# A change to a kernel

A Trainium2 kernel in Tile. Each change is traced through the code before it is run; then its result is given, and at the end why.

## The inputs

From the reference program:

~~~python
D_MODEL = 1024
BATCH = 1
SEQ = 256
DEPTH = 1
ATT_Q_HEADS = 8
ATT_KV_HEADS = 2
ATT_HEAD_DIM = 64
WINDOW = 128
ATT_BLOCK = 128
GLA_HEADS = 4
GLA_DK = 64
GLA_DV = 128
GLA_GATE_RANK = 16
GLA_GATE_NORMALIZER = 16.0
GLA_CHUNK = 64
N_EXPERTS = 32
TOP_K = 4
D_EXPERT = 1024
SWIGLU_LIMIT = 7.0
SWIGLU_ALPHA = 1.702
MOE_BLOCK = 128
NORM_EPS = 1e-6
ATT_WIDTH = ATT_Q_HEADS * ATT_HEAD_DIM
ATT_KV_WIDTH = ATT_KV_HEADS * ATT_HEAD_DIM
GLA_K_WIDTH = GLA_HEADS * GLA_DK
GLA_V_WIDTH = GLA_HEADS * GLA_DV
MIX_WIDTH = ATT_WIDTH + GLA_V_WIDTH
IN_SPLITS = (ATT_WIDTH, ATT_KV_WIDTH, ATT_KV_WIDTH, GLA_K_WIDTH, GLA_K_WIDTH, GLA_V_WIDTH, GLA_V_WIDTH, GLA_GATE_RANK)
IN_WIDTH = 2 * ATT_WIDTH + 2 * ATT_KV_WIDTH + 2 * GLA_K_WIDTH + 2 * GLA_V_WIDTH + GLA_GATE_RANK - ATT_WIDTH
D_FF = 2816
A_HEADS = 8
A_HEAD_DIM = 64
A_WIDTH = A_HEADS * A_HEAD_DIM
MOBA_BLOCK = 256
MOBA_TOPK = 3
Q_CHUNK = 64
G_GROUPS = 8
G_CHUNK = 128
G_WIDTH = 512
G_GROUP_DIM = G_WIDTH // G_GROUPS
def setup_inputs(seed=0):
    out = dict(first_inputs(seed))
    for name, value in second_inputs(seed + 1).items():
        if name != "x":
            out[name + "_2"] = value
    return out
def setup_inputs(seed=0):
    import zlib
    import numpy as np
    out = dict(_drawn_inputs(seed))
    spreads = {}
    factors = {'g_post_mix': 4.626,
     'g_post_ffn': 8.0,
     'g_gla_norm': 2.715,
     'sinks': 4.359,
     'b_router': 3.606,
     'b_mlp1': 7.807,
     'b_mlp2': 8.0,
     'ffn1_norm_2': 2.792,
     'mix_norm_2': 2.812,
     'gmlp_ln_g_2': 8.0,
     'gmlp_ln_b_2': 45.82,
     'gmlp_b_s_2': 3.798,
     'b_gate_2': 8.0,
     'ffn2_norm_2': 3.149}
    for name, (base, spread) in spreads.items():
        noise = np.random.default_rng([zlib.crc32(name.encode()), seed]).standard_normal(out[name].shape)
        drawn = base * np.exp(spread * noise) if base else spread * noise
        out[name] = __import__('jax').numpy.asarray(drawn.astype(out[name].dtype))
    for name, factor in factors.items():
        out[name] = (out[name] * factor).astype(out[name].dtype)
    return out
~~~

## The kernel

This version passes the check below. Parts that the changes do not touch are left out, as marked.

~~~python
from contextlib import ExitStack
import numpy as np
import concourse.bass as bass
import concourse.tile as tile
from concourse import mybir
from concourse.bass import ds
from concourse._compat import with_exitstack
F32 = mybir.dt.float32
F32R = mybir.dt.float32r
BF16 = mybir.dt.bfloat16
I32 = mybir.dt.int32
U32 = mybir.dt.uint32
AF = mybir.ActivationFunctionType
OP = mybir.AluOpType
AX = mybir.AxisListType
ET = mybir.EngineType
T = 256
D = 1024
KD = D // 128
NE = 32
CAP = 64
FF = 2816
NF = FF // 128
EPS = 1e-6
NEG = -3.0e38
# ... lines 26 to 33 stand in the diff
    nc = tc.nc
    dbg = dbg or {}
    def dump(name, ap):
        if name in dbg:
            nc.gpsimd.dma_start(dbg[name], ap)
    const = ctx.enter_context(tc.tile_pool(name="const", bufs=1))
    xpool = ctx.enter_context(tc.tile_pool(name="xres", bufs=2))
    ring = ctx.enter_context(tc.tile_pool(name="ring", bufs=1))
    rst = ctx.enter_context(ExitStack())
    mconst = rst.enter_context(tc.tile_pool(name="mconst", bufs=1))
    b13 = mconst.tile([128, 2 * D], BF16, name="b13")
    oh3 = mconst.tile([128, NE], BF16, name="oh3")
    b2 = mconst.tile([32, D], F32, name="b2")
    psA = ctx.enter_context(tc.tile_pool(name="psA", bufs=4, space=bass.MemoryType.PSUM))
    psW = ctx.enter_context(tc.tile_pool(name="psW", bufs=4, space=bass.MemoryType.PSUM))
    ctx.enter_context(tc.manual_schedule())
    def acc(name):
        return psA.tile([128, 512], F32, name=name, tag="acc")
    def wps(name):
        return psW.tile([128, 512], F32, name=name, tag="w")
    chunks = []
    state = {"loaded": 0}
    slots = [(ring, "chunk", NA, 10 ** 9)] * NA
    slot_of = {}
    tiles = {}
    where = {}
    def add(key, *parts):
        where[key] = len(chunks)
        chunks.append(parts)
    def load_more():
        while state["loaded"] < len(chunks) and slots:
            i = state["loaded"]
            s = slots.pop(0)
            if i >= s[3]:
# ... lines 68 to 71 left out
            for view, src in chunks[i]:
                nc.sync.dma_start(view(t), src)
            state["loaded"] += 1
    def raw(key):
        return tiles[where[key]]
    def done(key):
        slots.append(slot_of[where[key]])
        load_more()
# ... lines 80 to 103 left out
    for e in range(n_experts):
        for k in range(KD):
            add(("m1", e, k), (flat(2048), I["w_mlp1"][0, e, k * 128:(k + 1) * 128, :]))
        for k in range(4):
            add(("m2", e, k), (cols(2, 1024), I["w_mlp2"][0, e, k * 256:(k + 1) * 256, :]
# ... lines 109 to 128 left out
    x_tok = xpool.tile([128, 2, D], F32, name="x_tok", tag="x")
# ... lines 130 to 135 left out
    for name, n in names:
        row[name] = r
        src = I[name] if len(I[name].shape) == 1 else I[name][0]
        nc.scalar.dma_start(vecs[r:r + n, :], src.rearrange("(c p) -> c p", p=128))
# ... lines 140 to 144 left out
    def bcast(name, n, src):
        t = const.tile([128, n], F32, name=name)
        nc.scalar.dma_start(t, bass.AP(tensor=src.tensor, offset=src.offset, ap=[[0, 128], [1, n]]))
# ... lines 148 to 159 left out
    ident = const.tile([128, 128], F32, name="ident")
# ... lines 161 to 166 left out
    nc.vector.memset(avg, 1.0 / D)
    pat = [[1, 128]]
    nc.gpsimd.affine_select(ident, ones, pat, OP.is_equal, 0.0, base=0, channel_multiplier=-1)
    nc.gpsimd.affine_select(upper, ones, pat, OP.is_ge, 0.0, base=0, channel_multiplier=-1)
    nc.gpsimd.affine_select(strict, ones, pat, OP.is_gt, 0.0, base=0, channel_multiplier=-1)
# ... lines 172 to 176 left out
    for q in range(4):
        nc.vector.tensor_copy(fold[32 * q:32 * q + 32, :], ident[0:32, 0:32])
# ... lines 179 to 198 left out
    slot1 = iota("slot1", CAP, 1)
# ... lines 200 to 202 left out
    def transpose(dst, src):
        nc.tensor.transpose(dst, src, ident)
    def split(pool, src, shape, name, tag, bufs, hi_view=None):
        hi = pool.tile(shape, F32R, name=name + "h", tag=tag + "h", bufs=bufs)
        lo = pool.tile(shape, F32R, name=name + "l", tag=tag + "l", bufs=bufs)
        nc.scalar.activation(hi, src, AF.Copy)
        nc.vector.tensor_tensor(lo, src, hi.bitcast(F32), op=OP.subtract)
        return hi, lo
    def mm3(ps, wl, xl, nk, first=True, k0=0):
        (wh, wo), (xh, xo) = wl, xl
        for k in range(nk):
            for a, b in ((wh(k), xh[:, k0 + k, :]), (wh(k), xo[:, k0 + k, :]), (wo(k), xh[:, k0 + k, :])):
                nc.tensor.matmul(ps, a, b, start=first, stop=False, skip_group_check=True)
# ... lines 216 to 227 left out
    class Rstd:
# ... lines 229 to 231 left out
        def add(self, c, square):
            if self.p is None:
                self.p = self.ps("st")
            g = c % 4
            nc.tensor.matmul(self.p[32 * g:32 * g + 32, :T], avg[:, 0:32], square, start=(c < 4), stop=(c >= 4),
                             tile_position=(0, 32 * g), skip_group_check=True)
        def tokens(self):
# ... lines 239 to 242 left out
            for b in range(2):
                nc.tensor.matmul(q[:, b:b + 1], part[:, b * 128:(b + 1) * 128], over32[:, 0:1], start=(b == 0),
                                 stop=(b == 1), skip_group_check=True)
# ... lines 246 to 249 left out
        def rows(self):
            u = self.ps("st3")
            for b in range(2):
                nc.tensor.matmul(u[:, b * 128:(b + 1) * 128], self.y[:, b:b + 1].to_broadcast([128, 128]), ident,
                                 start=(b == 0), stop=(b == 1), skip_group_check=True)
            return u[:, :T]
    def gain_split(pool, x, gain):
        hi = pool.tile([128, KD, T], F32R, name="nhi", tag="nhi", bufs=1)
        lo = pool.tile([128, KD, T], F32R, name="nlo", tag="nlo", bufs=1)
        for c in range(KD):
            nc.scalar.activation(hi[:, c, :], x[:, c, :], AF.Copy, scale=gain(c))
# ... lines 261 to 263 left out
    def rstd_of(pool, x):
# ... lines 265 to 272 left out
        nc.vector.tensor_copy(rs, st.rows())
        return rs
    def down3(banks, w, xh, xl, first):
        wh, wl = w
        for c in range(KD):
# ... lines 278 to 280 left out
            for a, b in ((wh[:, cs], xh), (wh[:, cs], xl), (wl[:, cs], xh)):
                nc.tensor.matmul(o, a, b, start=f, stop=False, skip_group_check=True)
# ... lines 283 to 286 left out
    class Attention:
# ... lines 288 to 291 left out
        def scores(self, i):
            pool, qT, kT, mask = self.pool, self.qT, self.kT(i), self.mask
            ps = [wps("sc0"), wps("sc1")]
            for s in range(2):
                r = slice(64 * s, 64 * s + 64)
                nc.tensor.matmul(ps[s][:, 128:384], qT[r, i, 128:256], kT[r, :], start=True, stop=False,
                                 skip_group_check=True)
                nc.tensor.matmul(ps[s][:, 0:128], qT[r, i, 0:128], kT[r, 0:128], start=False, stop=True,
                                 skip_group_check=True)
# ... lines 301 to 307 left out
            if self.sink is not None:
                sb = self.sink[:, None, 2 * i:2 * i + 2].to_broadcast([128, 2, 2])
# ... lines 310 to 313 left out
            for h in range(2):
                for b, sl in ((0, slice(0, 128)), (1, slice(128, 384))):
                    nc.scalar.activation(S[:, h, sl], S[:, h, sl], AF.Exp, bias=nm[:, b, h:h + 1],
                                         accum_out=l[:, b, h:h + 1])
            if self.sink is not None:
                nc.vector.tensor_tensor(l, l, es, op=OP.add)
            nc.vector.reciprocal(rl, l)
            for b, sl in ((0, slice(0, 128)), (1, slice(128, 384))):
                n = sl.stop - sl.start
                nc.vector.tensor_tensor(S[:, :, sl], S[:, :, sl], rl[:, b, :][:, :, None].to_broadcast([128, 2, n]),
                                        op=OP.mult)
        def values(self, i):
            S = self.S.pop(i)
            PT = self.pool.tile([128, 2, 3, 128], F32, name="PT", tag="PT", bufs=1)
            for h in range(2):
# ... lines 329 to 331 left out
                nc.scalar.activation(PT[:, h], pt[:, :384].rearrange("p (s q) -> p s q", s=3), AF.Copy)
            po = wps("pvo")
            for b in range(2):
                for s in range(2):
# ... lines 336 to 338 left out
                    if b == 0:
                        nc.tensor.matmul(o[:, 0:256], v, PT[:, s, 0:2, :], start=True, stop=False, skip_group_check=True)
                    else:
                        nc.tensor.matmul(o[:, 128:256], v, PT[:, s, 2, :], start=False, stop=True,
                                         skip_group_check=True)
            nc.scalar.activation(self.hi[:, i, :], po[:, :T], AF.Copy)
            nc.vector.tensor_tensor(self.lo[:, i, :], po[:, :T], self.hi[:, i, :].bitcast(F32), op=OP.subtract)
    class Units:
        def __init__(self, pool, bufs, ahead):
            self.pool, self.bufs, self.ahead = pool, bufs, ahead
            self.items, self.got, self.next = [], {}, 0
        def plan(self, key, view, last, spec=None):
            self.items.append((key, view, last, spec))
        def emit_to(self, n):
            while self.next < min(n, len(self.items)):
                key, view, last, spec = self.items[self.next]
                src = view(raw(key))
                hi = self.pool.tile([128, 1024], F32R, name="uh", tag="uh", bufs=self.bufs)
                lo = self.pool.tile([128, 1024], F32R, name="ul", tag="ul", bufs=self.bufs)
                vh, vl = (hi, lo) if spec is None else (spec(hi), spec(lo))
                nc.scalar.activation(vh, src, AF.Copy)
                nc.vector.tensor_tensor(vl, src, vh.bitcast(F32), op=OP.subtract)
                self.got[self.next] = (hi, lo)
                self.next += 1
                if last:
                    done(key)
        def get(self, i):
            self.emit_to(i + 1 + self.ahead)
# ... lines 367 to 372 left out
    modT = const.tile([128, 48], F32, name="modT")
# ... lines 374 to 379 left out
    def twice(j):
        return lambda t: t.rearrange("p (k n) -> p k n", n=256)[:, :, j * 64:(j + 1) * 64][:, :, None, :] \
            .to_broadcast([128, KD, 2, 64])
# ... lines 383 to 386 left out
    with ExitStack() as ph:
        P = ph.enter_context(tc.tile_pool(name="pre", bufs=1, side="right"))
# ... lines 389 to 401 left out
        nc.tensor.transpose(p[:, 128:160], cvec, ident[0:32, 0:32])
# ... lines 403 to 419 left out
        def modulate(i, ks):
            if 0 in ks:
                modp[i] = acc("modp")
            p = modp[i]
            for k in ks:
                w = raw(("ada", i, k))
# ... lines 426 to 428 left out
                done(("ada", i, k))
        def modulated(i):
# ... lines 431 to 436 left out
            nc.vector.tensor_tensor(modT[:, 16 * i:16 * i + 16].rearrange("p (g b) -> p b g", g=4),
# ... lines 438 to 446 left out
        rs = st.rows()
        xn = sq
        for c in range(0, KD, 2):
            nc.vector.tensor_tensor(xn[:, c:c + 2, :], xT[:, c:c + 2, :], rs[:, None, :].to_broadcast([128, 2, T]),
# ... lines 451 to 453 left out
        dump("mod0", modT[:, 0:16])
        nc.vector.scalar_tensor_tensor(gs[:, 0, :], modT[:, 8:16], 1.0, vT[:, 0:8], op0=OP.add, op1=OP.mult)
        ts = {}
        for c in range(KD + 1):
            if c < KD:
                t = ts[c] = E.tile([128, T], F32, name="nt", tag="nt", bufs=3)
                nc.vector.tensor_scalar(t, xn[:, c, :], gs[:, 0, c:c + 1], modT[:, c:c + 1], op0=OP.mult, op1=OP.add)
                nc.scalar.activation(h1h[:, c, :], t, AF.Copy)
# ... lines 462 to 464 left out
        Z = S0.enter_context(tc.tile_pool(name="att", bufs=1, side="right"))
# ... lines 466 to 485 left out
        def to_tok(src, dst):
            pt = wps("tt")
            for b in range(2):
                transpose(pt[:, b * 128:(b + 1) * 128], src[:, b * 128:(b + 1) * 128])
            nc.vector.tensor_copy(dst, pt[:, :256].rearrange("p (b c) -> p b c", b=2))
        def logit_shift():
            p = wps("lb")
            for k in range(KD):
                nc.tensor.matmul(p[:, 0:NE], modT[:, 24 + k:25 + k].to_broadcast([128, 128]), w_rt[:, k, :],
                                 start=(k == 0), stop=(k == KD - 1))
            nc.vector.tensor_tensor(lbias, p[:, 0:NE], rout_b, op=OP.add)
        def first_biases():
            for n in range(0, 2 * D, 512):
# ... lines 499 to 509 left out
        nc.scalar.dma_start(b2, I["b_mlp2"][0])
        nc.gpsimd.memset(oh3[96:128, :], 0.0)
        nc.gpsimd.memset(b13[96:128, :], 0.0)
        for q in range(3):
            nc.gpsimd.tensor_copy(oh3[32 * q:32 * q + 32, :], ident[0:32, 0:32])
        bT = Z.tile([128, 8, 64], F32, name="bT")
        gl = Z.tile([128, 512], F32, name="gl")
        qs, ks, kd, qe = (Z.tile([128, 2, T], F32, name=n) for n in ("qs", "ks", "kd", "qe"))
# ... lines 518 to 526 left out
        def gla_gate():
# ... lines 528 to 533 left out
            for b in range(2):
                nc.tensor.matmul(pz[:, b * 256:(b + 1) * 256], gaT[:, b * 128:(b + 1) * 128], w_up,
                                 start=(b == 0), stop=False, skip_group_check=True)
# ... lines 537 to 539 left out
            nc.scalar.activation(ge, ge, AF.Ln, bias=1.0)
            nc.vector.scalar_tensor_tensor(gl, pz, 0.0, ge, op0=OP.min, op1=OP.subtract)
            nc.vector.tensor_scalar(gl, gl, 1.0 / 16.0, None, op0=OP.mult)
        def gla_sums():
            pb = wps("bp")
            for j in range(2):
                for b in range(2):
                    nc.tensor.matmul(pb[:, j * 256 + b * 128:j * 256 + (b + 1) * 128],
                                     gl[:, b * 256 + j * 128:b * 256 + (j + 1) * 128], ublk,
                                     start=(j == 0 and b == 0), stop=False, skip_group_check=True)
# ... lines 550 to 552 left out
        def gla_scale():
            def g64(t):
                return t.rearrange("p j (n t) -> p (j n) t", t=64)
            mid = bT[:, :, 31:32].to_broadcast([128, 8, 64])
            last = bT[:, :, 63:64].to_broadcast([128, 8, 64])
            for dst, src, a, b in ((qs, gqT, bT, mid), (ks, gkT, mid, bT), (kd, gkT, last, bT), (qe, gqT, bT, None)):
                t = Z.tile([128, 8, 64], F32, name="gexp", tag="gexp", bufs=2)
                if b is None:
# ... lines 561 to 564 left out
                nc.vector.tensor_tensor(g64(dst), g64(src), t, op=OP.mult)
        def gla_scores():
            for h in range(4):
                pa = wps("pa")
                r = slice(64 * (h % 2), 64 * (h % 2) + 64)
                for b in range(2):
                    t = slice(b * 128, (b + 1) * 128)
                    nc.tensor.matmul(pa[:, b * 128:(b + 1) * 128], ks[r, h // 2, t], qs[r, h // 2, t],
                                     start=(b == 0), stop=False, skip_group_check=True)
                nc.vector.copy_predicated(AT[:, h, :, :], ublk_i[:, None, :].to_broadcast([128, 2, 128]),
# ... lines 575 to 580 left out
        def gla_states():
            for n in range(3):
                pkv = wps("pkv")
                r = slice(64 * (n % 2), 64 * (n % 2) + 64)
                for j in range(2):
                    nc.tensor.matmul(pkv[:, j * 256:(j + 1) * 256], kdt[r, n // 2, j, :],
                                     gv[r, n // 2, j * 256:(j + 1) * 256], start=(j == 0), stop=False,
                                     skip_group_check=True)
# ... lines 589 to 598 left out
        def gla_out(b):
            po = wps("po")
            for h in range(4):
                nc.tensor.matmul(po[:, h * 128:(h + 1) * 128], AT[:, h, b, :], gv[:, b, h * 128:(h + 1) * 128],
                                 start=(h == 0), stop=False, skip_group_check=True)
            for j in range(2):
                for c in range(2):
# ... lines 606 to 608 left out
                    nc.tensor.matmul(po[64 * c:64 * c + 64, j * 256:(j + 1) * 256], qe[:, j, n * 64:(n + 1) * 64],
                                     sts[:, n - 1, j, :], start=False, stop=False, skip_group_check=True)
            nc.scalar.activation(o_sb[:, b], po.rearrange("p (h v) -> p h v", h=4), AF.Copy)
# ... lines 612 to 621 left out
        def gla_end(h):
# ... lines 623 to 625 left out
            of = Z.tile([128, T], F32, name="of", tag="of", bufs=2)
            nc.vector.scalar_tensor_tensor(of, pt[:, :T], 0.5, sgT[:, h, :], op0=OP.mult, op1=OP.mult)
            nc.scalar.activation(mixh[:, 4 + h, :], of, AF.Copy)
# ... lines 629 to 634 left out
        def m(i, *ks):
            return lambda: modulate(i, ks)
        after = {
            6: pieces(gla_gate, lambda: A.scores(0), m(1, 0, 1)),
            7: pieces(gla_sums, lambda: A.scores(1)),
            8: pieces(lambda: A.values(0), m(1, 2, 3)),
            9: pieces(lambda: A.scores(2)),
            10: pieces(gla_scale, lambda: A.values(1), m(1, 4, 5, 6, 7)),
# ... lines 643 to 651 left out
        for u in range(19):
            ps = wps("proj")
            mm3(ps[:, :T], pair(U.get(u)), (h1h, h1l), KD)
            if u < 4:
                nc.scalar.activation(qT[:, u, :], ps[:, :T], AF.Copy)
            elif u < 6:
                nc.scalar.activation(kT[:, u - 4, :], ps[:, :T], AF.Copy)
            elif u == 6 or 11 <= u < 15:
                tmp = Y.tile([128, T], F32, name="vtmp", tag="vtmp", bufs=2)
                nc.scalar.activation(tmp, ps[:, :T], AF.Copy)
                tr.append((tmp, av if u == 6 else gv[:, :, (u - 11) * 128:(u - 10) * 128]))
            elif u < 9:
                nc.scalar.activation(gkT[:, u - 7, :], ps[:, :T], AF.Copy)
            elif u < 11:
                nc.scalar.activation(gqT[:, u - 9, :], ps[:, :T], AF.Copy, scale=0.125)
# ... lines 667 to 673 left out
                after[u]()
        S1.close()
        S3 = ph.enter_context(ExitStack())
        Y = S3.enter_context(tc.tile_pool(name="wout", bufs=1, side="right"))
        more_slots(rst, "ringb", NB, state["moe_end"])
        gla_norm()
        nc.vector.tensor_tensor(gs[:, 1, :], modT[:, 16:24], vT[:, 8:16], op=OP.mult)
        nc.vector.scalar_tensor_tensor(gs[:, 2, :], modT[:, 32:40], 1.0, vT[:, 16:24], op0=OP.add, op1=OP.mult)
        nc.vector.tensor_tensor(gs[:, 3, :], modT[:, 40:48], vT[:, 24:32], op=OP.mult)
        U = Units(Y, 2, 1)
        for j in range(4):
            rows2(U, ("out", j))
        y_ps = [acc("y") for _ in range(4)]
        for k in range(8):
            if k == 2:
                for h in range(4):
                    gla_end(h)
                dump("mixT", mixh.bitcast(F32))
            down3(y_ps, U.get(k), mixh[:, k, :], mixl[:, k, :], k == 0)
        S3.close()
        S0.close()
    with ExitStack() as ph:
        P = ph.enter_context(tc.tile_pool(name="moe", bufs=1, side="right"))
        RS = ph.enter_context(ExitStack())
        R = RS.enter_context(tc.tile_pool(name="route", bufs=1, side="right"))
        more_slots(rst, "ringc", NC, state["moe_end"])
        hth = P.tile([128, 2, D], F32R, name="hth")
        htl = P.tile([128, 2, D], F32R, name="htl")
        q1 = P.tile([128, 2, NE], F32, name="q1")
        gt2 = P.tile([128, 2, NE, 2], F32, name="gt2")
        nit = P.tile([128, NE], I32, name="nit")
        def select(qsl, n, tag="sel", bufs=2):
            sel = P.tile([128, 2, n, CAP], F32R, name="sel", tag=tag, bufs=bufs)
            for b in range(2):
# ... lines 708 to 737 stand in the diff
        for q in range(4):
            nc.scalar.activation(ysq[:, 2 * q:2 * q + 2, :], y_ps[q].rearrange("p (a t) -> p a t", a=2), AF.Square)
            st.add(2 * q, ysq[:, 2 * q, :])
            st.add(2 * q + 1, ysq[:, 2 * q + 1, :])
        for c in range(KD):
            nc.scalar.activation(yg[:, c, :], y_ps[c // 2][:, (c % 2) * 256:(c % 2) * 256 + 256], AF.Copy,
                                 scale=gs[:, 1, c:c + 1])
        st.tokens()
        rs = st.rows()
        x1 = xpool.tile([128, KD, T], F32, name="x1", tag="x")
        st = Rstd(R, wps)
        pl = wps("pl")
        for c in range(0, KD, 2):
            cs = slice(c, c + 2)
            nc.vector.tensor_tensor(yg[:, cs, :], yg[:, cs, :], rs[:, None, :].to_broadcast([128, 2, T]), op=OP.mult)
            nc.vector.tensor_tensor(x1[:, cs, :], yg[:, cs, :], xT[:, cs, :], op=OP.add)
            nc.scalar.activation(ysq[:, cs, :], x1[:, cs, :], AF.Square)
            for k in (c, c + 1):
                nc.scalar.activation(yg[:, k, :], x1[:, k, :], AF.Copy, scale=gs[:, 2, k:k + 1])
                st.add(k, ysq[:, k, :])
                g = k % 4
                nc.tensor.matmul(pl[32 * g:32 * g + 32, :T], w_rt[:, k, :], yg[:, k, :], start=(k < 4), stop=(k >= 4),
                                 tile_position=(0, 32 * g), skip_group_check=True)
        dump("x1T", x1)
        lpart = R.tile([128, T], F32, name="lpart")
        nc.scalar.activation(lpart, pl[:, :T], AF.Copy)
        yt = st.tokens()
        pl = wps("pl2")
        for b in range(2):
            nc.tensor.matmul(pl[:, b * 32:(b + 1) * 32], lpart[:, b * 128:(b + 1) * 128], fold, start=(b == 0),
                             stop=(b == 1), skip_group_check=True)
        rt = R.tile([128, 2, NE], F32, name="rt")
        for b in range(2):
# ... lines 771 to 774 left out
        for q in range(2):
            for b in range(2):
                for c in range(4):
                    transpose(pts[2 * q + b][:, c * 128:(c + 1) * 128], yg[:, q * 4 + c, b * 128:(b + 1) * 128])
                nc.scalar.activation(hth[:, b, q * 512:(q + 1) * 512], pts[2 * q + b], AF.Copy, scale=yt[:, b:b + 1])
        v8 = R.tile([128, 2, 8], F32, name="v8")
        i8 = R.tile([128, 2, 8], U32, name="i8")
        if8 = R.tile([128, 2, 8], F32, name="if8")
        for b in range(2):
            nc.vector.max(v8[:, b, :], rt[:, b, :])
        for b in range(2):
            nc.vector.max_index(i8[:, b, :], v8[:, b, :], rt[:, b, :])
        nc.vector.tensor_copy(if8, i8)
        oh = R.tile([128, 2, 4, NE], F32, name="oh")
        M = R.tile([128, 2, NE], F32, name="M")
        for b in range(2):
            nc.vector.tensor_tensor(oh[:, b], iota_e[:, None, :].to_broadcast([128, 4, NE]),
                                    if8[:, b, 0:4][:, :, None].to_broadcast([128, 4, NE]), op=OP.is_equal)
        for b in range(2):
            nc.vector.tensor_reduce(M[:, b, :], oh[:, b].rearrange("p k e -> p e k"), axis=AX.X, op=OP.add)
        pp = wps("pp")
        nc.tensor.matmul(pp[:, 0:32], strict, M[:, 0, :], start=True, stop=False, skip_group_check=True)
        nc.tensor.matmul(pp[:, 32:64], ones, M[:, 0, :], start=False, stop=False, skip_group_check=True)
        nc.tensor.matmul(pp[:, 32:64], strict, M[:, 1, :], start=False, stop=False, skip_group_check=True)
        nc.tensor.matmul(pp[:, 64:96], ones, M[:, 0, :], start=False, stop=False, skip_group_check=True)
        nc.tensor.matmul(pp[:, 64:96], ones, M[:, 1, :], start=False, stop=True, skip_group_check=True)
        ex = R.tile([128, 2, 4], F32, name="ex")
        es = R.tile([128, 2, 2], F32, name="esum")
        nc.vector.tensor_tensor(ex, v8[:, :, 0:4], v8[:, :, 0:1].to_broadcast([128, 2, 4]), op=OP.subtract)
        nc.scalar.activation(ex, ex, AF.Exp)
        nc.vector.scalar_tensor_tensor(q1, pp[:, 0:64].rearrange("p (b e) -> p b e", b=2), 1.0, M,
                                       op0=OP.add, op1=OP.mult)
        sel0 = group_select(0)
        for q in range(2):
            for b in range(2):
# ... lines 810 to 816 stand in the diff
        nc.vector.tensor_tensor(ex, ex, es[:, 1, :][:, :, None].to_broadcast([128, 2, 4]), op=OP.mult)
        for b in range(2):
            nc.vector.tensor_tensor(og[:, b], oh[:, b], ex[:, b, :][:, :, None].to_broadcast([128, 4, NE]), op=OP.mult)
            nc.vector.tensor_reduce(gt2[:, b, :, 1], og[:, b].rearrange("p k e -> p e k"), axis=AX.X, op=OP.add)
            nc.vector.tensor_copy(gt2[:, b, :, 0], tokid[:, b:b + 1].to_broadcast([128, NE]))
        ni = R.tile([128, 2, NE], F32, name="ni")
        nc.vector.tensor_scalar(ni[:, 0, :], pp[:, 64:96], float(CAP) + 0.5, None, op0=OP.is_gt)
        for j in range(2, T // CAP):
            nc.vector.tensor_scalar(ni[:, 1, :], pp[:, 64:96], float(j * CAP) + 0.5, None, op0=OP.is_gt)
            nc.vector.tensor_tensor(ni[:, 0, :], ni[:, 0, :], ni[:, 1, :], op=OP.add)
        nc.vector.tensor_copy(nit, ni[:, 0, :])
        gd = R.tile([128, 2, NE], F32, name="gd")
        gT = P.tile([32, T], F32, name="gT")
        nc.vector.tensor_copy(gd, gt2[:, :, :, 1])
        pt = wps("gtp")
        for b in range(2):
            transpose(pt[0:32, b * 128:(b + 1) * 128], gd[:, b, :])
        nc.scalar.activation(gT, pt[0:32, :T], AF.Copy)
        dump("gT", gT)
        RS.close()
        more_slots(rst, "ringd", ND, state["moe_end"])
        o_ps = [acc("moe_o") for _ in range(4)]
        def o_view(c):
            return o_ps[c // 2][:, (c % 2) * 256:(c % 2) * 256 + 256]
        def slots_of(e, sel, j, tg, sg):
            pm = wps("pm")
            for b in range(2):
                for c in range(2):
                    nc.tensor.matmul(pm[64 * c:64 * c + 64, 0:2], sel[:, b, j, :].bitcast(F32), gt2[:, b, e, :],
                                     start=(b == 0), stop=(b == 1), skip_group_check=True)
            nc.vector.tensor_copy(tg, pm[:, 0:2])
            if sg is not None:
                nc.vector.tensor_scalar(sg, iota_t, pm[:, 0:1], None, op0=OP.is_equal)
        def up_start(us, e):
            for r in range(2):
                for c in range(2):
                    nc.tensor.matmul(us[r][64 * c:64 * c + 64, :], oh3[:, e:e + 1].to_broadcast([128, CAP]),
                                     b13[:, (2 * r + c) * 512:(2 * r + c + 1) * 512], start=True, stop=False,
                                     skip_group_check=True)
        def up_k(us, w, k, xg, j):
            for r in range(2):
                for c in range(2):
                    nc.tensor.matmul(us[r][64 * c:64 * c + 64, :], xg[:, k, j * CAP:(j + 1) * CAP],
                                     w[:, (2 * r + c) * 512:(2 * r + c + 1) * 512], start=False,
                                     stop=(k == KD - 1), skip_group_check=True)
        def glu(us):
            a_sb = P.tile([128, 2, 256], F32, name="a_sb", tag="a_sb", bufs=2)
            for r in range(2):
                uv = us[r].rearrange("p (f s) -> p f s", s=2)
                g = P.tile([128, 256], F32, name="g", tag="g", bufs=2)
                s = P.tile([128, 256], F32, name="s", tag="s", bufs=2)
                l = P.tile([128, 256], F32, name="l", tag="l", bufs=2)
                nc.vector.tensor_scalar(g, uv[:, :, 0], 7.0, None, op0=OP.min)
                nc.scalar.activation(s, g, AF.Sigmoid, scale=1.702)
                nc.vector.tensor_scalar(l, uv[:, :, 1], -7.0, 7.0, op0=OP.max, op1=OP.min)
                nc.vector.tensor_tensor(g, g, s, op=OP.mult)
                nc.vector.scalar_tensor_tensor(a_sb[:, r, :], l, 1.0, g, op0=OP.add, op1=OP.mult)
            return a_sb
        def turn(a_sb, aT):
            pt = wps("apt")
            for r in range(2):
                for h in range(2):
                    transpose(pt[:, (2 * r + h) * 128:(2 * r + h + 1) * 128], a_sb[:, r, h * 128:(h + 1) * 128])
                nc.scalar.activation(aT[:, r * 256:(r + 1) * 256], pt[:, r * 256:(r + 1) * 256], AF.Copy)
        def down_q(yp, w, q, aT):
            r, c = q // 2, q % 2
            for h in range(2):
                for dh in range(2):
                    nc.tensor.matmul(yp[64 * dh:64 * dh + 64, :],
# ... lines 886 to 900 stand in the diff
        tgx = P.tile([128, 2], F32, name="tgx")
        aTx = P.tile([128, 512], F32, name="aTx")
        xgx = P.tile([128, KD, CAP], F32, name="xgx")
        def next_slots(e):
# ... lines 905 to 911 stand in the diff
            return sg
        def further(e):
            next_slots(e)
            us = [wps("u0"), wps("u1")]
            up_start(us, e)
# ... lines 917 to 923 stand in the diff
            turn(glu(us), aTx)
# ... lines 925 to 983 stand in the diff
        og = E.tile([128, KD, T], F32, name="og2")
        st = Rstd(E, wps)
        for q in range(4):
            nc.scalar.activation(osq[:, 2 * q:2 * q + 2, :], o_ps[q].rearrange("p (a t) -> p a t", a=2), AF.Square)
            st.add(2 * q, osq[:, 2 * q, :])
            st.add(2 * q + 1, osq[:, 2 * q + 1, :])
        for c in range(KD):
            nc.scalar.activation(og[:, c, :], o_view(c), AF.Copy, scale=gs[:, 3, c:c + 1])
        st.tokens()
        rs = st.rows()
        x2 = xpool.tile([128, KD, T], F32, name="x2", tag="x")
        for c in range(0, KD, 2):
            cs = slice(c, c + 2)
            nc.vector.tensor_tensor(og[:, cs, :], og[:, cs, :], rs[:, None, :].to_broadcast([128, 2, T]), op=OP.mult)
            nc.vector.tensor_tensor(x2[:, cs, :], og[:, cs, :], x1[:, cs, :], op=OP.add)
        dump("x2T", x2)
    with ExitStack() as ph:
        P = ph.enter_context(tc.tile_pool(name="blk2", bufs=1, side="right"))
        U = Units(P, 5, 3)
        def halves(key):
            U.plan(key, whole(0), False, k128)
            U.plan(key, whole(1), True, k128)
        def rows2(key):
            U.plan(key, lambda t: t[:, 0:1024], False)
            U.plan(key, lambda t: t[:, 1024:2048], True)
        order = {}
        def reg(name):
            order[name] = len(U.items)
        def plan_ffn(n):
            seq = []
            for f in range(NF):
                seq.append(("gu", f))
                if f:
                    seq.append(("d", f - 1))
            seq.append(("d", NF - 1))
            for kind, f in seq:
                p, a = divmod(f, 2)
# ... lines 1021 to 1028 left out
        def ffn(n, x, gain, seq, x_out):
# ... lines 1030 to 1032 left out
            for kind, f in seq:
                if kind == "gu":
# ... lines 1035 to 1037 left out
                    if rs is None:
# ... lines 1039 to 1041 left out
                    nc.vector.tensor_tensor(gu, ps.rearrange("p (a t) -> p a t", a=2),
                                            rs[:, None, :].to_broadcast([128, 2, T]), op=OP.mult)
# ... lines 1044 to 1047 left out
                else:
                    if dps is None:
# ... lines 1050 to 1082 left out
        with ExitStack() as mx:
# ... lines 1084 to 1091 left out
            m2 = mx.enter_context(ExitStack())
            W = m2.enter_context(tc.tile_pool(name="mix2a", bufs=1, side="right"))
# ... lines 1094 to 1096 left out
            m3 = m2.enter_context(ExitStack())
# ... lines 1098 to 1115 left out
            def to_tok2(src, dst):
                pt = wps("tt2")
                for b in range(2):
                    transpose(pt[:, b * 128:(b + 1) * 128], src[:, b * 128:(b + 1) * 128])
# ... lines 1120 to 1122 left out
            for j in IN2:
                for a in range(2):
                    kind, i = divmod(2 * j + a, 4)
                    ps = wps("z2")
                    mm3(ps[:, :T], pair(U.get(order[("in2", j, a)])), xn, KD)
                    if rs is None:
# ... lines 1129 to 1152 left out
                if j == IN2[5]:
                    for q in range(2):
# ... lines 1155 to 1157 left out
                        nc.scalar.activation(wT[:, q * 4:q * 4 + 4, :], pt.rearrange("p (g i) -> p g i", g=4), AF.Copy)
# ... lines 1159 to 1174 left out
            for i in range(4):
                pm = wps("mx")
                for s in range(2):
                    nc.tensor.matmul(pm[64 * s:64 * s + 64, :T], ident[0:32, 2 * i + s:2 * i + s + 1].to_broadcast([32, 64]),
                                     bs[:, None, :].to_broadcast([32, 2, 128]), start=True, stop=False,
                                     skip_group_check=True)
                for b in range(2):
                    for s in range(2):
                        g = 2 * i + s
                        nc.tensor.matmul(pm[64 * s:64 * s + 64, b * 128:(b + 1) * 128], vg[:, b, g * 64:(g + 1) * 64],
                                         wT[:, g, :], start=False, stop=False, skip_group_check=True)
                t = W3.tile([128, T], F32, name="gmt", tag="gmt", bufs=2)
                nc.vector.tensor_tensor(t, pm[:, :T], ug[:, i, :], op=OP.mult)
                nc.scalar.activation(gmh[:, i, :], t, AF.Copy)
# ... lines 1189 to 1191 left out
            W3 = m2.enter_context(tc.tile_pool(name="mix2c", bufs=1, side="right"))
            A = Attention(W3, q2, lambda i: k2[:, i, :], v2, lambda h: 64 * h, mask2, None, ath, atl)
            A.scores(0)
            for j in range(8):
                for a in range(2):
# ... lines 1197 to 1200 left out
                    nc.scalar.activation(gts[:, c, :], gts[:, c, :], AF.Tanh, scale=0.5, bias=hb[:, c:c + 1])
# ... lines 1202 to 1206 left out
            m2.close()
# ... lines 1208 to 1210 left out
            for s, act in (("bg", (gmh, gml)), ("ba", (ath, atl))):
                for j in range(2):
                    for a in range(2):
                        u = U.get(order[(s, j, a)])
                        for o in range(2):
# ... lines 1216 to 1221 left out
                            else:
# ... lines 1223 to 1225 left out
                                nc.scalar.activation(mgh[:, c, :], gts[:, c, :], AF.Copy)
# ... lines 1227 to 1252 left out
        o_tok = P.tile([128, 2, D], F32, name="o_tok", tag="sq", bufs=1)
        for b in range(2):
            for q in range(2):
                sl = slice(q * 512, (q + 1) * 512)
                if q:
                    nc.scalar.activation(o_tok[:, b, sl], pts[2 * b + q], AF.Copy, scale=y[:, b:b + 1])
# ... lines 1259 to 1282 left out
~~~

## The check

Each version is built for the chip and then run in the instruction-level simulator with its race detector on. The run must end, and the outputs must be finite and agree with the reference within bounds. A version can fail by a data race, a semaphore race, a deadlock, NaN or inf, wrong values, a read of memory that it has not written, or a refusal by the build. The simulator fills memory that was never written with NaN and refuses most reads of bytes that still belong to an earlier tile. Tile gives a tile its slot at its first write; tiles of one tag take their slots in the order in which the code first writes them, while other ready work may be reordered; a deadlock over slots is found when the kernel is built.

## Change 1, to the kernel above

~~~diff
--- before.py
+++ after.py
@@ -26,8 +26,8 @@
 GB = 2
 NA = 4
 NB = 2
-NC = 4
-ND = 2
+NC = 3
+ND = 3
 IN2 = (6, 7, 8, 9, 0, 1, 2, 3, 4, 5)
 @with_exitstack
 def body(ctx: ExitStack, tc: tile.TileContext, I, out, dbg=None, n_experts=NE):
@@ -708,30 +708,35 @@
                 nc.vector.tensor_tensor(sel[:, b, 0:n, :], slot1[:, None, :].to_broadcast([128, n, CAP]),
                                         qsl(b).to_broadcast([128, n, CAP]), op=OP.is_equal)
             return sel
-        def gather(sel, n, xg=None):
-            if xg is None:
-                xg = P.tile([128, KD, n * CAP], F32, name="xg", tag="xg", bufs=2)
+        def gather_rows(sel, n):
             w = n * CAP
-            for c in range(0, KD, 2):
+            xr = P.tile([128, D], F32, name="xr", tag="xr", bufs=1)
+            for q in range(2):
+                p = wps("xrp")
+                f = True
+                for b in range(2):
+                    for h in (hth, htl):
+                        nc.tensor.matmul(p[0:w, :], sel[:, b, 0:n, :], h[:, b, q * 512:(q + 1) * 512], start=f, stop=False,
+                                         skip_group_check=True)
+                        f = False
+                nc.scalar.activation(xr[0:w, q * 512:(q + 1) * 512], p[0:w, :], AF.Copy)
+            return xr
+        def gather_cols(xr, n, xg):
+            w = n * CAP
+            for q in range(0, KD, 4):
                 p = wps("xgp")
-                f = True
-                for a in range(2):
-                    for b in range(2):
-                        for h in (hth, htl):
-                            nc.tensor.matmul(p[:, a * w:(a + 1) * w], h[:, b, (c + a) * 128:(c + a + 1) * 128],
-                                             sel[:, b, 0:n, :], start=f, stop=False, skip_group_check=True)
-                            f = False
-                for a in range(2):
-                    nc.scalar.activation(xg[:, c + a, 0:w], p[:, a * w:(a + 1) * w], AF.Identity,
-                                         bias=modT[:, 24 + c + a:25 + c + a])
-            return xg
+                for c in range(4):
+                    nc.tensor.transpose(p[:, c * w:(c + 1) * w], xr[0:w, (q + c) * 128:(q + c + 1) * 128], ident[0:w, 0:w])
+                nc.vector.tensor_tensor(xg[:, q:q + 4, 0:w], p[:, 0:4 * w].rearrange("p (c s) -> p c s", c=4),
+                                        modT[:, 24 + q:28 + q][:, :, None].to_broadcast([128, 4, w]), op=OP.add)
+        def group_size(gi):
+            return min(GB, n_experts - gi * GB)
         def group_select(gi):
             e0 = gi * GB
-            n = min(GB, n_experts - e0)
+            n = group_size(gi)
             return select(lambda b: q1[:, b, e0:e0 + n][:, :, None], n)
-        def group(gi):
-            sel = group_select(gi)
-            return sel, gather(sel, min(GB, n_experts - gi * GB))
+        def group_tile(gi):
+            return P.tile([128, KD, group_size(gi) * CAP], F32, name="xg", tag="xg", bufs=2)
         ysq = R.tile([128, KD, T], F32, name="ysq")
         yg = R.tile([128, KD, T], F32, name="yg")
         st = Rstd(R, wps)
@@ -810,7 +815,9 @@
                 sl = slice(q * 512, (q + 1) * 512)
                 nc.vector.scalar_tensor_tensor(htl[:, b, sl], pts[2 * q + b], yt[:, b:b + 1],
                                                hth[:, b, sl].bitcast(F32), op0=OP.mult, op1=OP.subtract)
-        cur = sel0, gather(sel0, min(GB, n_experts))
+        xg0 = group_tile(0)
+        gather_cols(gather_rows(sel0, group_size(0)), group_size(0), xg0)
+        cur = sel0, xg0
         og = R.tile([128, 2, 4, NE], F32, name="og")
         nc.vector.tensor_reduce(es[:, 0, :], ex, axis=AX.X, op=OP.add)
         nc.vector.reciprocal(es[:, 1, :], es[:, 0, :])
@@ -886,15 +893,17 @@
                                      aT[:, (2 * r + h) * 128 + c * 64:(2 * r + h) * 128 + (c + 1) * 64],
                                      w[:, h * 1024 + dh * 512:h * 1024 + (dh + 1) * 512],
                                      start=(q + h == 0), stop=(q + h == 4), skip_group_check=True)
-        def spread(yp, tg, sg):
-            yh = P.tile([128, 512], F32R, name="yh", tag="yh", bufs=1)
-            yl = P.tile([128, 512], F32R, name="yl", tag="yl", bufs=1)
+        def rows_out(yp, tg):
+            yh = P.tile([128, 512], F32R, name="yh", tag="yh", bufs=2)
+            yl = P.tile([128, 512], F32R, name="yl", tag="yl", bufs=2)
             nc.scalar.activation(yh, yp, AF.Copy, scale=tg[:, 1:2])
             nc.vector.scalar_tensor_tensor(yl, yp, tg[:, 1:2], yh.bitcast(F32), op0=OP.mult, op1=OP.subtract)
+            return yh, yl
+        def spread(rows, sg):
             for dd in range(4):
                 for dh in range(2):
                     p = slice(64 * dh, 64 * dh + 64)
-                    for y in (yh, yl):
+                    for y in rows:
                         nc.tensor.matmul(o_view(dh * 4 + dd), y[p, dd * 128:(dd + 1) * 128], sg[p, :],
                                          start=False, stop=False, skip_group_check=True)
         NX = T // CAP - 1
@@ -905,7 +914,7 @@
             nc.vector.tensor_scalar(q1[:, :, e:e + 1], q1[:, :, e:e + 1], -float(CAP), None, op0=OP.add)
             sel = select(lambda b: q1[:, b, e:e + 1][:, :, None], 1, "sel1", 1)
             slots_of(e, sel, 0, tgx, None)
-            gather(sel, 1, xgx)
+            gather_cols(gather_rows(sel, 1), 1, xgx)
         def rows_of(tg):
             sg = P.tile([128, T], F32R, name="sg1", tag="sg1", bufs=1)
             nc.vector.tensor_scalar(sg, iota_t, tg[:, 0:1], None, op0=OP.is_equal)
@@ -917,7 +926,7 @@
             def load(key):
                 w = P.tile([128, 2048], F32, name="wx", tag="wx", bufs=1)
                 for view, src in chunks[where[key]]:
-                    nc.sync.dma_start(view(w), src)
+                    nc.gpsimd.dma_start(view(w), src)
                 return w
             for k in range(KD):
                 up_k(us, load(("m1", e, k)), k, xgx, 0)
@@ -925,59 +934,72 @@
             yp = wps("yp")
             for q in range(4):
                 down_q(yp, load(("m2", e, q)), q, aTx)
-            spread(yp, tgx, rows_of(tgx))
+            spread(rows_out(yp, tgx), rows_of(tgx))
+        def slot_tiles(e, sel, j):
+            tg = P.tile([128, 2], F32, name="tg", tag="tg", bufs=2)
+            sg = P.tile([128, T], F32R, name="sg", tag="sg", bufs=2)
+            slots_of(e, sel, j, tg, sg)
+            return tg, sg
         ng = -(-n_experts // GB)
-        for gi in range(ng):
-            nxt = None
-            for j in range(min(GB, n_experts - gi * GB)):
-                e = gi * GB + j
-                if j == GB - 1 and gi + 1 < ng:
-                    nxt = group(gi + 1)
-                tg = P.tile([128, 2], F32, name="tg", tag="tg", bufs=2)
-                sg = P.tile([128, T], F32R, name="sg", tag="sg", bufs=2)
-                aT = P.tile([128, 512], F32, name="aT", tag="aT", bufs=2)
-                slots_of(e, cur[0], j, tg, sg)
-                more = nc.values_load(nit[0:1, e:e + 1], min_val=0, max_val=NX)
+        nsel = xr = late = None
+        nxt = slot_tiles(0, cur[0], 0)
+        for e in range(n_experts):
+            gi, j = divmod(e, GB)
+            tg, sg = nxt
+            aT = P.tile([128, 512], F32, name="aT", tag="aT", bufs=2)
+            more = nc.values_load(nit[0:1, e:e + 1], min_val=0, max_val=NX)
+            with tc.If(more > 0):
+                next_slots(e)
+            vs = [wps("v0"), wps("v1")]
+            us = [wps("u0"), wps("u1")]
+            up_start(us, e)
+            for h in range(2):
+                ks = range(4 * h, 4 * h + 4)
+                for k in ks:
+                    up_k(us, raw(("m1", e, k)), k, cur[1], j)
+                if h:
+                    a_sb = glu(us)
                 with tc.If(more > 0):
-                    next_slots(e)
-                us = [wps("u0"), wps("u1")]
-                vs = [wps("v0"), wps("v1")]
-                up_start(us, e)
-                for h in range(2):
-                    ks = range(4 * h, 4 * h + 4)
+                    if h == 0:
+                        up_start(vs, e)
                     for k in ks:
-                        up_k(us, raw(("m1", e, k)), k, cur[1], j)
+                        up_k(vs, raw(("m1", e, k)), k, xgx, 0)
                     if h:
-                        a_sb = glu(us)
-                    with tc.If(more > 0):
-                        if h == 0:
-                            up_start(vs, e)
-                        for k in ks:
-                            up_k(vs, raw(("m1", e, k)), k, xgx, 0)
-                        if h:
-                            turn(glu(vs), aTx)
-                    for k in ks:
-                        done(("m1", e, k))
-                turn(a_sb, aT)
-                if e == 0:
-                    for c in range(KD):
-                        nc.tensor.matmul(o_view(c), b2[:, c * 128:(c + 1) * 128], gT, start=(c % 2 == 0), stop=False,
-                                         skip_group_check=True)
+                        turn(glu(vs), aTx)
+                for k in ks:
+                    done(("m1", e, k))
+                if h == 0:
+                    if late is not None:
+                        spread(*late)
+                    else:
+                        for c in range(KD):
+                            nc.tensor.matmul(o_view(c), b2[:, c * 128:(c + 1) * 128], gT, start=(c % 2 == 0), stop=False,
+                                             skip_group_check=True)
+            if j == 0 and gi + 1 < ng:
+                nsel = group_select(gi + 1)
+                xr = gather_rows(nsel, group_size(gi + 1))
+            if j == GB - 1 and gi + 1 < ng:
+                xg = group_tile(gi + 1)
+                gather_cols(xr, group_size(gi + 1), xg)
+                cur = nsel, xg
+            if e + 1 < n_experts:
+                nxt = slot_tiles(e + 1, cur[0], (e + 1) % GB)
+            turn(a_sb, aT)
+            yp = wps("yp")
+            for q in range(4):
+                down_q(yp, raw(("m2", e, q)), q, aT)
+            late = rows_out(yp, tg), sg
+            with tc.If(more > 0):
                 yp = wps("yp")
                 for q in range(4):
-                    down_q(yp, raw(("m2", e, q)), q, aT)
-                spread(yp, tg, sg)
-                with tc.If(more > 0):
-                    yp = wps("yp")
-                    for q in range(4):
-                        down_q(yp, raw(("m2", e, q)), q, aTx)
-                    spread(yp, tgx, rows_of(tgx))
-                    with tc.If(more > 1):
-                        with tc.For_i(1, more, 1):
-                            further(e)
-                for q in range(4):
-                    done(("m2", e, q))
-            cur = nxt
+                    down_q(yp, raw(("m2", e, q)), q, aTx)
+                spread(rows_out(yp, tgx), rows_of(tgx))
+                with tc.If(more > 1):
+                    with tc.For_i(1, more, 1):
+                        further(e)
+            for q in range(4):
+                done(("m2", e, q))
+        spread(*late)
         rst.close()
         E = ph.enter_context(tc.tile_pool(name="moe_end", bufs=1, side="right"))
         osq = E.tile([128, KD, T], F32, name="osq")
~~~

### Trace

1. Hunks in order.
 - `NC` 4→3 and `ND` 2→3: weight-ring slots opened before routing and after `RS.close()`.
 - `gather` splits. `gather_rows` uses SBUF tag `xr` (bufs=1, [128, 1024] F32) and PSUM tag `w`. `gather_cols` uses tag `w`, `ident` and `modT`. `group` becomes `group_size` and `group_tile` (tag `xg`, bufs=2).
 - The first gather uses `xg0`.
 - `spread` splits into `rows_out` (tags `yh`, `yl`, now bufs=2) and `spread(rows, sg)`.
 - `next_slots` now calls `gather_cols(gather_rows(sel, 1), 1, xgx)`.
 - `load` in `further` moves from `nc.sync` to `nc.gpsimd`.
 - The expert loop is flattened: `tg`/`sg` are made one expert ahead, the scatter of expert e is deferred to e+1, and the row gather runs at j=0 with the column gather at j=GB-1.

2. Ring slots. NC+ND was 6 and is 6. Each chunk tile is presumably 2048 fp32 = 8192 bytes per partition. `xr` adds 4096 bytes, and the extra `yh` and `yl` add 2048 each. During routing one chunk fewer is open (−8192) against +8192 in pool `moe`. After routing the ring is as before, with 8192 bytes more in `moe`. The sizes of many other tiles are left out, so a total cannot be formed.

3. Are the operands of `gather_rows` legal? The stationary operand `sel[:, b, 0:n, :]` is F32R with 128 columns for n=2, or 64 for n=1. The moving operand is `h[:, b, q*512:(q+1)*512]`, F32R with 512 columns. The output `p[0:w, :]` is 512 fp32, one 2 KiB bank, which is the bound the Trainium skill gives in its PSUM page. `f` is True on the first of four matmuls only and all cover the same region, so the sum over two token blocks and hi/lo is complete. Values match the removed form, transposed.

4. `gather_cols`: `xr[0:w, 128 columns]` transposed through `ident[0:w, 0:w]` gives [128, w]. Four of these fill 4w = 512 columns (w=128) or 256 (w=64). Each lands in its own columns, so a clearing of written-bits costs nothing. The add reads one PSUM tensor and one SBUF tensor, `modT[:, 24+q:28+q]`. Channel q+c gets bias column 24+q+c, as before. With n=1 only rows 0:64 of `xr` are written and only those are read. The values are right.

5. PSUM tag `w`, four slots. Expert body: `up_start(us, e)` writes u0 and u1; the conditional at h=0 writes v0 and v1: four. `glu(us)` reads u0 and u1 before `turn(glu(vs), aTx)` first writes `apt`, so a slot is free. The later `xrp`, `xgp`, `pm`, `apt` and `yp` come after the v pair is read. Listing `vs` before `us` has no effect, since slots go at first write. This closes.

6. Do `tg` and `sg` (bufs=2) suffice? At the end of e=0, `slot_tiles(1, ...)` writes the second `sg` while `sg_0` is kept for `late`. At e=1, h=0, `spread(*late)` reads `sg_0`. At the end of e=1, `slot_tiles(2, ...)` takes the free slot. `tg_0` is last read in `rows_out(yp, tg)`. Two suffice, also at e=31, where no next pair is made and the final `spread(*late)` drains it.

7. `yh`/`yl`, bufs=2. At e=0 `rows_out` writes yh_0, kept until e=1. The conditional writes a second `yh` and spreads it at once. `further` writes a third, which can take the second's slot from the free pool. yh_1 follows the spread of yh_0. Enough, given a free pool.

8. `o_ps`: at e=0, `late is None`, so the b2 matmuls with `start=(c % 2 == 0)` run at h=0, before any spread in the e=0 conditional. The first start in each bank precedes all accumulation. This holds.

9. `load` on gpsimd: fp32 to fp32, no cast, and `wx` is tracked by Tile. Nothing is wrong with it.

10. Now `xr`, bufs=1. Who holds the slot? Before the loop: `gather_cols(gather_rows(sel0, ...), ...)` writes xr_a and reads it at once; it is free. At e=0, the conditional `next_slots(0)` writes xr_b, reads it, and frees it. At e=0 (gi=0, j=0), `xr = gather_rows(nsel, group_size(1))` writes xr_c. Its only reader is `gather_cols(xr, group_size(gi + 1), xg)` under `if j == GB - 1`, reached at e=1. Until then xr_c keeps the sole slot.

11. Is another `xr` first written between? Yes. Still in e=0, `further(e)` inside `tc.If(more > 1)` / `tc.For_i(1, more, 1)` calls `next_slots(e)`, hence `gather_rows(sel, 1)`, hence `P.tile([128, D], F32, name="xr", tag="xr", bufs=1)` and an `activation` into xr_d. Next, e=1 opens with `with tc.If(more > 0): next_slots(e)`, which writes xr_e, also ahead of `gather_cols`. xr_d needs xr_c released, and xr_c's last reader is traced in e=1.

12. Could the reader be moved ahead of xr_d's write? It lies in code after the end of the `tc.If` and `tc.For_i` that hold xr_d, and past the e=1 conditional that calls `next_slots(e)`. Instructions inside a conditional are scheduled as a discrete unit and not interleaved with those outside, and `tc.manual_schedule()` is active. The Python variable `xr` also keeps naming xr_c, so a new tile does not replace it. Could a runtime `more` of 0 avoid this? No: the bodies are traced and given slots at build whatever the counts, and `NX = T // CAP - 1 = 3` is not a build-time zero.

13. Same check on the neighbours: `nsel` uses tag `sel` (bufs=2), while `next_slots` uses the separate tag `sel1`; sel_0 and sel_1 fit in two. `xgx` is separate from `xg`. xg_0 and xg_1 fit in two, with xg_2 first written at e=3 after the last read of xg_0 at e=1. Only `xr` is shared between the held use and the conditional use.

14. Weighing. The values, banks and other tags hold. The single `xr` slot is held from the end of e=0 to the end of e=1, across two conditional writers of the same tag, for every pair except the last. The write of xr_d waits for a release that comes only later in the order, on every schedule the conditional structure allows. The forecast is a deadlock over slots found at build.

Verdict before the run: it deadlocks (chance of passing: 4 in 100).

### Result

The version deadlocked.

~~~text
DeadlockException: Deadlock detected!
Tile yh_2311 (needed by I-2293, BassTileConditionalBlock from kernel.py::992) is waiting for a slot of tag 'yh' (without tag= or offset=, a tile's tag is its name) of pool 'moe' (bufs=2); only 1 of that tag's slots is held (by yh_2289), but this control-flow block can't start until as many are free as its body uses.
If the tiles on a line above must be live at the same time, raise bufs= for their tag or give some of them another tag.
  line 1301, in kernel: with tile.TileContext(nc) as tc:
~~~

## Trying a fix

The message names `yh`, which step 7 passed: conditional block I-2293 needs yh_2311, while yh_2289 holds 1 of 2 slots. At e=0 `late = rows_out(yp, tg), sg` keeps its `yh` until `spread(*late)` at e=1. The block after it calls `rows_out` itself and again through `further`, so its body likely uses both slots and must find both free before starting. Deferring the scatter set this off; `yl` is alike. `xr` has the same slip, as steps 10 and 11 found: its only slot is held across blocks calling `next_slots`. A repair must give the conditional tiles slots that no outside tile holds. Own tags `yhx` and `ylx` split the two buffers one and one; the conditional `xr` borrows `wx`, used only in conditionals, so no space is added.

~~~diff
--- before.py
+++ after.py
@@ -709,7 +709,7 @@
                                         qsl(b).to_broadcast([128, n, CAP]), op=OP.is_equal)
             return sel
-        def gather_rows(sel, n):
+        def gather_rows(sel, n, tag="xr"):
             w = n * CAP
-            xr = P.tile([128, D], F32, name="xr", tag="xr", bufs=1)
+            xr = P.tile([128, D], F32, name="xr", tag=tag, bufs=1)
             for q in range(2):
                 p = wps("xrp")
@@ -894,7 +894,7 @@
                                      w[:, h * 1024 + dh * 512:h * 1024 + (dh + 1) * 512],
                                      start=(q + h == 0), stop=(q + h == 4), skip_group_check=True)
-        def rows_out(yp, tg):
-            yh = P.tile([128, 512], F32R, name="yh", tag="yh", bufs=2)
-            yl = P.tile([128, 512], F32R, name="yl", tag="yl", bufs=2)
+        def rows_out(yp, tg, x=""):
+            yh = P.tile([128, 512], F32R, name="yh" + x, tag="yh" + x, bufs=1)
+            yl = P.tile([128, 512], F32R, name="yl" + x, tag="yl" + x, bufs=1)
             nc.scalar.activation(yh, yp, AF.Copy, scale=tg[:, 1:2])
             nc.vector.scalar_tensor_tensor(yl, yp, tg[:, 1:2], yh.bitcast(F32), op0=OP.mult, op1=OP.subtract)
@@ -915,5 +915,5 @@
             sel = select(lambda b: q1[:, b, e:e + 1][:, :, None], 1, "sel1", 1)
             slots_of(e, sel, 0, tgx, None)
-            gather_cols(gather_rows(sel, 1), 1, xgx)
+            gather_cols(gather_rows(sel, 1, "wx"), 1, xgx)
         def rows_of(tg):
             sg = P.tile([128, T], F32R, name="sg1", tag="sg1", bufs=1)
@@ -935,5 +935,5 @@
             for q in range(4):
                 down_q(yp, load(("m2", e, q)), q, aTx)
-            spread(rows_out(yp, tgx), rows_of(tgx))
+            spread(rows_out(yp, tgx, "x"), rows_of(tgx))
         def slot_tiles(e, sel, j):
             tg = P.tile([128, 2], F32, name="tg", tag="tg", bufs=2)
@@ -994,5 +994,5 @@
                 for q in range(4):
                     down_q(yp, raw(("m2", e, q)), q, aTx)
-                spread(rows_out(yp, tgx), rows_of(tgx))
+                spread(rows_out(yp, tgx, "x"), rows_of(tgx))
                 with tc.If(more > 1):
                     with tc.For_i(1, more, 1):
~~~

`yhx` and `ylx` are written and spread inside the block, so one slot each serves in turn, as `sg1` already does. The outer `yh` is read at h=0 before the next `rows_out`, so one slot suffices. The conditional `xr` is read before `load` writes `wx`, whose 2048 columns already cover its 1024. Space does not grow. The remaining risk is a fault the deadlock hid, such as a race in the deferred work. Chance of passing: 77 in 100.

The patched version passed the check.

The pass confirms that the patch cures the slot deadlock, which is found when the kernel is built; the run after the build was in the simulator and not on a chip. The `xr` hunk was not run alone, so its need is unproven. The message also offers raising `bufs=`, which was not tried. The outer rows give up their second slot, and in `further` the first weight load must now wait until the gathered rows leave `wx`. The stagger and the deferred scatter stay.

## Why change 1 failed

The message gives the rule for this case: this control-flow block starts only when as many slots of tag `yh` are free as its body uses, whatever is live at one moment inside it. Before the change, `spread` wrote and read its `yh` and `yl` in one call with `bufs=1`, so no slot of either tag was held when the block started.

On a chip. The build stops while the instructions are being ordered, so no program exists and nothing reaches a chip.

The trace in hindsight. The forecast of a slot deadlock was right, but by another tag: steps 10 to 12 followed `xr`, whereas the message names `yh`. The hold on `xr` is real in the code. The patched version keeps it and moves the conditional writers to the tag `wx`, but no run shows a deadlock over `xr` alone.

Step 7 is false in "Enough, given a free pool": it counts the slots live in turn inside the body. The block's body writes two `yh` tiles and needs two free at its start; only one was.

Step 13 is false: "Only `xr` is shared between the held use and the conditional use"; `yh` and `yl` are too. Step 14's "other tags hold" fails likewise.

Step 2's open space total is settled: the patched version keeps `xr` and adds no space, and it passes. `load` on gpsimd from step 9 also stands in it.

To carry over. When a tile's reader is deferred past a `tc.If` or `tc.For_i`, count the tiles of its tag that the whole block body first writes, nested helpers included, up to the tag's `bufs`, and compare with the slots free when the block starts, not with what is live at one moment inside it. The limit at `bufs` shows in the patched version: the same body writes two tiles of tag `yhx` with `bufs=1`, and it builds because no slot of that tag is held when the block starts.
